# A change to a kernel

A Trainium2 kernel in Tile for eight cores. Each change is traced through the code before it is run; then its result is given, and at the end why.

## The inputs

From the reference program:

~~~python
D_MODEL = 1024
BATCH = 1
SEQ = 1024
DEPTH = 1
N_META = 16
GRID_W = 64
M_HEADS = 4
M_DV = 256
M_DK = 128
M_INNER = M_HEADS * M_DV
M_CONV = 3
M_CHUNK = 64
NA_HEADS = 8
NA_DH = 64
NA_INNER = NA_HEADS * NA_DH
NA_WIN_H_MAX = 8
NA_WIN_W = 16
NA_SEG_W = NA_WIN_W
NA_REGION_W = 2 * NA_WIN_W
N_BRANCH = 2
D_FF = 4 * D_MODEL
EPS = 1e-6
NEG_LOG_GATE = -1e9
OFF_MX = 0
OFF_MO = OFF_MX + M_INNER
OFF_MG = OFF_MO + M_INNER
OFF_Q = OFF_MG + 4 * M_HEADS
OFF_K = OFF_Q + NA_INNER
OFF_V = OFF_K + NA_INNER
OFF_G = OFF_V + NA_INNER
D_IN_PROJ = OFF_G + N_BRANCH * D_MODEL
kernel_name = "hybrid_mlstm_natten_block"
_first_inputs = setup_float32
_narrow_inputs = setup_float32
~~~

The reference program's inputs, by name, type and shape, before any split over the cores:

~~~text
x: bfloat16 [1, 1024, 1024]
meta_tokens: bfloat16 [16, 1024]
norm1_g: bfloat16 [1024]
w_in: bfloat16 [1024, 5648]
mlstm_conv_w: bfloat16 [3, 1, 1024]
mlstm_conv_b: bfloat16 [1024]
mlstm_wq: bfloat16 [4, 256, 128]
mlstm_wk: bfloat16 [4, 256, 128]
mlstm_gate_b: bfloat16 [4, 4]
mlstm_norm_g: bfloat16 [4, 256]
mlstm_skip: bfloat16 [1024]
na_q_norm_g: bfloat16 [64]
na_k_norm_g: bfloat16 [64]
na_rpb: bfloat16 [8, 15, 31]
na_meta_bias: bfloat16 [8, 16]
w_branch_a: bfloat16 [1024, 1024]
w_branch_b: bfloat16 [512, 1024]
w_out: bfloat16 [1024, 1024]
norm2_g: bfloat16 [1024]
w_ff1: bfloat16 [1024, 4096]
w_ff2: bfloat16 [4096, 1024]
~~~

## The kernel

This version passes the check below. Parts that the changes do not touch are left out, as marked.

~~~python
import numpy as np
import ml_dtypes
import concourse.bass as bass
import concourse.tile as tile
from concourse import mybir
from contextlib import ExitStack
BF = mybir.dt.bfloat16
F32 = mybir.dt.float32
ACT = mybir.ActivationFunctionType
ALU = mybir.AluOpType
AX = mybir.AxisListType
NEG = -1.0e30
RG = [list(range(8))]
OFF_O, OFF_G4, OFF_Q, OFF_K, OFF_V, OFF_G = 1024, 2048, 2064, 2576, 3088, 3600
# ... lines 15 to 46 left out
def kernel(tc: tile.TileContext, ins: dict, outs: list) -> None:
    nc = tc.nc
    pid = nc.partition_id()
    hh = pid // 2
    jj = pid % 2
    jd = pid // 4
    x = ins["x"][0]
    w_in = ins["w_in"].rearrange("(k p) n -> p k n", p=128)
    out = outs[0][0]
    ctab = nc.inline_tensor(_consts(), name="ctab")
    cbt = nc.inline_tensor(_consts_bf(), name="cbt")
    tz = nc.dram_tensor("rpb_pad", [15, 128], BF)
    with ExitStack() as es:
        P0 = es.enter_context(tc.sbuf_pool(name="P", bufs=1))
        WP = es.enter_context(tc.sbuf_pool(name="WP", bufs=11))
# ... lines 62 to 64 left out
        ps2 = es.enter_context(tc.psum_pool(name="ps2", bufs=1))
        P = fe.enter_context(tc.sbuf_pool(name="PF", bufs=1))
        T1 = fe.enter_context(tc.sbuf_pool(name="T1", bufs=1))
        T2 = fe.enter_context(tc.sbuf_pool(name="T2", bufs=2))
        def bank(dt=F32):
            return ps1.tile([128, 2048 // (4 if dt == F32 else 2)], dt, name="bk", tag="bk")
        def gbank():
            return psg.tile([128, 512], F32, name="gk", tag="gk")
        eps6 = P0.tile([128, 1], F32, name="eps6")
        nc.gpsimd.memset(eps6[:], 1e-6)
# ... lines 75 to 81 stand in the diff
        xr2 = [big((128, 4, 1024)) for _ in range(2)]
        xt = []
        def load_x(t):
# ... lines 85 to 93 stand in the diff
        nc.scalar.dma_start(out=xsm[17:18, :], in_=x[bass.ds(512 - jj, 1), :])
        load_x(1)
        w_tm = P.tile([128, 8, 196], BF, name="w_tm")
# ... lines 97 to 114 stand in the diff
        nc.sync.dma_start(out=wq[:], in_=ins["mlstm_wq"].rearrange("h (c p) d -> p (h c) d", p=128))
        nc.sync.dma_start(out=wk[:], in_=ins["mlstm_wk"].rearrange("h (c p) d -> p (h c) d", p=128))
        B2 = P.tile([128, 14, 64], BF, name="B2")
        tzap = tz[:, :]
        for half in range(2):
            src = bass.AP(tensor=tzap.tensor, offset=tzap.offset + (1 - half) * 128, ap=[[1, 64], [128, 14], [1, 64]])
            nc.sync.dma_start(out=B2[half * 64:(half + 1) * 64, :, :], in_=src)
        vrow = P.tile([22, 128], BF, name="vrow")
        nc.gpsimd.dma_start(out=vrow[8:14, :], in_=ins["mlstm_conv_w"].rearrange("w o (c p) -> (w o c) p", p=128))
        nc.gpsimd.dma_start(out=vrow[14:16, :], in_=ins["mlstm_conv_b"].rearrange("(c p) -> c p", p=128))
        for r, nm in ((20, "na_q_norm_g"), (21, "na_k_norm_g")):
            for e in range(2):
                nc.gpsimd.dma_start(out=vrow[r:r + 1, e * 64:(e + 1) * 64], in_=ins[nm].rearrange("(o d) -> o d", o=1))
        nc.gpsimd.dma_start(out=vrow[0:8, :], in_=ins["norm2_g"].rearrange("(k p) -> k p", p=128))
        nc.gpsimd.dma_start(out=vrow[16:18, :], in_=ins["mlstm_skip"].rearrange("(c p) -> c p", p=128))
        nc.gpsimd.dma_start(out=vrow[18:20, :], in_=ins["mlstm_norm_g"].rearrange("h (c p) -> (h c) p", p=128))
        gbB = P.tile([128, 4], BF, name="gbB")
        with nc.allow_non_contiguous_dma(reason="gate bias to every partition"):
            nc.gpsimd.dma_start(out=gbB[:], in_=ins["mlstm_gate_b"].rearrange("(o g) h -> o (g h)", o=1).partition_broadcast(128).rearrange("p o g -> p (o g)"))
        onesF = P.tile([128, 128], F32, name="onesF")
        nc.gpsimd.memset(onesF[:], 1.0)
        mhalf = P0.tile([128, 16], F32, name="mhalf")
        nc.gpsimd.memset(mhalf[:], -0.5)
        wav = ins["w_branch_a"].rearrange("(k p) n -> p k n", p=128)
        wbv = ins["w_branch_b"].rearrange("(k p) n -> p k n", p=128)
        wov = ins["w_out"].rearrange("(k p) n -> p k n", p=128)
        w1v = ins["w_ff1"].rearrange("(k p) n -> p k n", p=128)
        w2v = ins["w_ff2"].rearrange("(k p) n -> p k n", p=128)
        def wload(pool, src, shape=(128, 8, 512), **kw):
            t = pool.tile(list(shape), BF, **(kw or dict(name="wbig", tag="wbig")))
            nc.sync.dma_start(out=t[:], in_=src)
            return t
        xTt = [big((128, 4, 1024)) for _ in range(2)]
# ... lines 148 to 154 stand in the diff
        def rsqrt(dst, src, n, mul, eps, pp=128):
            nc.vector.tensor_scalar(dst, src, mul, eps, op0=ALU.mult, op1=ALU.add)
            powm(dst, n, pp)
        def rsqrt_act(dst, src, scale, bias, pp=128):
            nc.scalar.activation(dst, src, ACT.Sqrt, scale=scale, bias=bias)
# ... lines 160 to 166 stand in the diff
        nc.vector.tensor_copy(g1[:], ptv[:, 0:8])
        xsT = P.tile([128, 8, 18], BF, name="xsT")
        ms = P.tile([128, 8], F32, name="ms")
        epx = P.tile([128, 8], F32, name="epx")
        rsx = P.tile([128, 8], F32, name="rsx")
        ssx = P.tile([128, 9], F32, name="ssx")
# ... lines 173 to 183 stand in the diff
                else:
                    nc.vector.tensor_scalar(dst, pt[:, 512:1024], g1[:, k:k + 1], None, op0=ALU.mult)
        def x_sq(t):
            src = xt[t // 2][:, t % 2, :]
            j1 = T2.tile([128, 1024], BF, name="sqa", tag="cva")
            if t % 2 == 0:
                nc.scalar.activation(j1[:], src, ACT.Square, accum_out=ssx[:, t:t + 1])
            else:
                nc.vector.tensor_tensor_reduce(out=j1[:], in0=src, in1=src, scale=1.0, scalar=0.0, op0=ALU.mult, op1=ALU.add, accum_out=ssx[:, t:t + 1])
        def x_stats(th):
# ... lines 194 to 200 stand in the diff
        vmx = P.tile([16, 64], BF, name="vmx")
# ... lines 202 to 208 stand in the diff
            sv = st[0:pp, 0:2 * nt]
            nc.vector.tensor_reduce(out=sv, in_=sq[0:pp, 0:nt, :].rearrange("p t (g d) -> p (t g) d", d=64), axis=AX.X, op=ALU.add)
            if ep is None:
                nc.vector.tensor_scalar(sv, sv, 1.0 / 64, 1e-6, op0=ALU.mult, op1=ALU.add)
# ... lines 213 to 219 stand in the diff
                                    in1=sv.rearrange("p (t g) -> p t g", g=2).unsqueeze(3).to_broadcast([pp, nt, 2, 64]), op=ALU.mult)
            return qk
        pqs = {}
        def tm_mm(u):
            pq = gbank()
            pq3 = pq[:, 0:392].rearrange("p (t n) -> p t n", t=2)
            for t in range(2):
                o0 = (2 * u + t) * 128
# ... lines 228 to 240 stand in the diff
            for t in range(2):
                nc.tensor.transpose(ptk[0:64, t * 128:(t + 1) * 128], qk[:, t, 0:64], identB)
                nc.tensor.transpose(ptk[0:64, 256 + t * 128:256 + (t + 1) * 128], qk[:, t, 64:128], identB)
            nc.scalar.activation(qT[:, u * 256:(u + 1) * 256].rearrange("p (b c) -> p b c", c=64)[:, :, ::-1],
                                 ptk[0:64, 0:256].rearrange("p (b c) -> p b c", c=64), ACT.Copy, scale=gqs[:])
# ... lines 246 to 294 stand in the diff
            nc.tensor.matmul(pqm[0:16, 0:196], lhsT=xsT[:, k, 0:16], rhs=w_tm[:, k, :], start=(k == 0), stop=(k == 7))
# ... lines 296 to 338 stand in the diff
        nc.gpsimd.memset(LF[:], 0.0)
        nc.gpsimd.memset(LI[:], 0.0)
        nc.gpsimd.memset(LP[:], 0.0)
        nc.vector.tensor_copy(LI[:].rearrange("p (d t) -> p t d", d=2)[:, 1:9, :], gi[:, 1:9, :])
        nc.vector.tensor_tensor(out=LI[:, 0:1], in0=gi[:, 0:1, 0], in1=ct[:, C_MP:C_MP + 1], op=ALU.add)
        nc.vector.tensor_tensor(out=xmT[:, 0, 1:513], in0=pm0[:], in1=rsB[:], op=ALU.mult)
        nc.vector.scalar_tensor_tensor(out=LF[:].rearrange("p (d t) -> p t d", d=2)[:, 1:9, :], in0=gf[:, 1:9, :], scalar=0.0, in1=gt[:, 1:9, :], op0=ALU.min, op1=ALU.subtract)
        nc.vector.scalar_tensor_tensor(out=LF[0:16, 0:1], in0=gf[0:16, 0:1, 0], scalar=0.0, in1=gt[0:16, 0:1, 0], op0=ALU.min, op1=ALU.subtract)
        cs = P.tile([128, 64], F32, name="cs")
        nc.vector.tensor_tensor_scan(out=LP[:, 1:10], data0=LF[:, 0:9], data1=LF[:, 0:9], initial=0.0, op0=ALU.add, op1=ALU.bypass)
# ... lines 349 to 354 stand in the diff
            nc.tensor.matmul(pb[:, d * 32:(d + 1) * 32], lhsT=onesF[:], rhs=LP[:, d * 32:(d + 1) * 32], start=False, stop=True)
        nc.vector.tensor_tensor(out=xmT[:, 1, 1:513], in0=pm1[:], in1=rsB[:], op=ALU.mult)
        ac = P.tile([128, 64], F32, name="ac")
        nc.vector.tensor_tensor(out=ac[:], in0=LI[:], in1=pb[:, 0:64], op=ALU.subtract)
        bc = P.tile([128, 64], F32, name="bc")
        nc.scalar.activation(bc[:], pb[:, 0:64], ACT.Copy)
        def o_mm(c):
            pmt = bank()
            for k in range(8):
                nc.tensor.matmul(pmt[:], lhsT=w_o[:, k, c * 128:(c + 1) * 128], rhs=xTk(k, bass.ds(jj * 512, 512)), start=(k == 0), stop=(k == 7))
            return pmt
        oT = P.tile([128, 2, 512], BF, name="oT")
        def o_post(c, pmt):
            t = T2.tile([128, 512], F32, name="cva", tag="cva")
            nc.vector.tensor_tensor(out=t[:], in0=pmt[:], in1=rsB[:], op=ALU.mult)
            nc.scalar.activation(oT[:, c, :], t[:], ACT.Tanh, scale=0.5)
        xo = P.tile([128, 2, 512], BF, name="xo")
        xmm = P.tile([128, 2, 16], BF, name="xmm")
        def conv_mm(src, c, n):
            pc = bank()
            for w in range(3):
                nc.tensor.matmul(pc[:, 0:n], lhsT=dgw[:, 2 * w + c, :], rhs=src[:, c, w:w + n], start=(w == 0), stop=(w == 2))
            a1 = T2.tile([128, 512], F32, name="cva", tag="cva")
            nc.vector.tensor_scalar(a1[:, 0:n], pc[:, 0:n], V(14 + c), None, op0=ALU.add)
            th = T1.tile([128, 512], F32, name="cvt", tag="cvt")
            nc.scalar.activation(th[:, 0:n], a1[:, 0:n], ACT.Tanh, scale=0.5)
            return a1, th
# ... lines 382 to 387 stand in the diff
        nc.vector.tensor_copy(aR[:], par[0:64, 0:128])
        cmx = P.tile([64, 1], F32, name="cmx")
        nc.vector.tensor_reduce(out=cmx[:], in_=aR[:], axis=AX.X, op=ALU.max)
        at = conv_mm(xmT, 0, 512)
        pcm = gbank()
# ... lines 393 to 403 left out
        at = conv_mm(xmT, 1, 512)
# ... lines 405 to 426 left out
        at = [conv_mm(xms, c, 16) for c in range(1)]
        conv_fin(xmm, 0, 16, at[0])
        at = conv_mm(xms, 1, 16)
# ... lines 430 to 433 left out
        vv = P.tile([128, 5, 257], BF, name="vv")
# ... lines 435 to 475 left out
        em = P.tile([128, 8], F32, name="em")
        ao = P.tile([128, 8], F32, name="ao")
# ... lines 478 to 483 left out
        ABt = P.tile([128, 2, 512], F32, name="ABt")
        QS = 0.5 * (128 ** -0.5)
        pqq = bank()
        for c in range(2):
            nc.tensor.matmul(pqq[:], lhsT=wq[:, c, :], rhs=xo[:, c, :], start=(c == 0), stop=(c == 1))
        pkk = bank()
        for c in range(2):
            nc.tensor.matmul(pkk[:], lhsT=wk[:, c, :], rhs=xo[:, c, :], start=(c == 0), stop=(c == 1))
        for d in range(2):
            pA = gbank()
            for i in range(4):
                nc.tensor.matmul(pA[:, i * 128:(i + 1) * 128], lhsT=oh[:, d * 4 + i:d * 4 + i + 1].to_broadcast([64, 128]), rhs=A[:], start=True, stop=True)
            nc.vector.tensor_copy(ABt[:, d, :], pA[:])
        nc.scalar.activation(em[:], em[:], ACT.Exp, scale=-1.0)
        Cm = P.tile([128, 257], F32, name="Cm")
        nc.vector.tensor_scalar(Cm[:], pCm[:, 0:257], flg[:, 1:2], None, op0=ALU.mult)
        qt = P.tile([128, 512], BF, name="qt")
# ... lines 501 to 506 stand in the diff
            nc.scalar.activation(wt[:], ABt[:, d, :], ACT.Exp, scale=-1.0, bias=bnd[:, d:d + 1])
            t = P.tile([128, 512], BF, name=f"qw{d}")
            nc.vector.tensor_tensor(out=t[:], in0=qt[:], in1=wt[:], op=ALU.mult)
            qw.append(t)
        xq = P0.tile([128, 8, 128], BF, name="xq")
        xqr = P.tile([128, 128], F32, name="xqr")
        nc.gpsimd.tensor_copy(xqr[:], rsB[:].rearrange("p (a b) -> p a b", b=128)[:, bass.ds(pid % 4, 1), :].rearrange("p a b -> p (a b)"))
        for e in range(2):
            nc.gpsimd.tensor_tensor(out=xq[:, 4 * e:4 * e + 4, :], in0=xTt[e][:, :, bass.ds(pid * 128, 128)], in1=xqr[:].unsqueeze(1).to_broadcast([128, 4, 128]), op=ALU.mult)
# ... lines 516 to 518 left out
        cm = ct[:, C_CM:C_CM + 64]
# ... lines 520 to 530 left out
        for n in range(4):
            nc.gpsimd.tensor_copy(vhalf[0:64, n, :], vna[0:64, 4 + n, :])
        gT = P0.tile([128, 16, 128], BF, name="gT")
        ob = P0.tile([128, 8, 64], BF, name="ob")
        nst = {}
        def na1(u):
            r = 2 * u
            r0 = min(max(r - 4, 0), 8)
            nk = 576 if r in (4, 6, 8, 10) else 512
            n = nk + 16
            pS = ps2.tile([128, 1024], F32, name="pS", tag="pS")
            ql = qT[:, u * 128:(u + 1) * 128]
            nc.tensor.matmul(pS[:, 0:512], lhsT=ql, rhs=kT[:, 16 + r0 * 64:16 + r0 * 64 + 512], start=True, stop=True)
# ... lines 544 to 549 stand in the diff
            nc.vector.tensor_scalar(mx[:], mx[:], -1.0, None, op0=ALU.mult)
            pr = T2.tile([128, 592], BF, name="pr")
            rs = T2.tile([128, 1], F32, name="rs")
            nc.scalar.activation(pr[:, 0:n], sc[:, 0:n], ACT.Exp, bias=mx[:], accum_out=rs[:])
            nst[u] = (pr, rs, r0, nk, n)
        def na2(u):
            pr, rs, r0, nk, n = nst[u]
            nc.vector.reciprocal(rs[:], rs[:])
            pT = bank(BF)
            for b in range(4):
                nc.tensor.transpose(pT[:, b * 128:(b + 1) * 128], pr[:, b * 128:(b + 1) * 128], identB)
            m = n - 512
            nc.tensor.transpose(pT[0:m, 512:640], pr[:, 512:n], identB)
            pTs = T2.tile([128, 640], BF, name="pTs")
            nc.vector.tensor_copy(pTs[:, 0:512], pT[:, 0:512])
            nc.scalar.activation(pTs[0:m, 512:640], pT[0:m, 512:640], ACT.Copy)
            nst[u] = (pTs, rs, r0, nk, m)
        def na3(u):
            pTs, rs, r0, nk, m = nst[u]
            po = bank()
            for b in range(4):
                nc.tensor.matmul(po[:, 0:64], lhsT=pTs[:, b * 128:(b + 1) * 128], rhs=vna[:, r0 // 2 + b, :], start=(b == 0), stop=False)
            vl = vhalf[0:m, u - 2, :] if nk == 576 else vmx[:]
            nc.tensor.matmul(po[:, 0:64], lhsT=pTs[0:m, 512:640], rhs=vl, start=False, stop=True)
            nc.scalar.activation(ob[:, u, :], po[:, 0:64], ACT.Copy, scale=rs[:])
        def gates(i):
            pg = gbank()
            for n in range(2):
                nn = 2 * i + n
# ... lines 579 to 620 stand in the diff
            hs = T1.tile([128, 256], F32, name="hs")
            hss = T2.tile([128, 1], F32, name="hss")
            nc.scalar.activation(hs[:], h[:], ACT.Square, accum_out=hss[:])
            nc.gpsimd.tensor_scalar(hss[:], hss[:], 1.0 / 256, 1e-6, op0=ALU.mult, op1=ALU.add)
            powm(hss[:], 1)
            mst[tb] = (h, hss)
        def m2b(tb):
            h, hss = mst[tb]
            hn = T2.tile([128, 256], BF, name="hn")
            nc.vector.tensor_scalar(hn[:], h[:], hss[:], None, op0=ALU.mult)
            mst[tb] = hn
        def m3(tb):
            hn = mst[tb]
            pth = bank(BF)
# ... lines 635 to 691 stand in the diff
        nc.vector.tensor_scalar(gh[:, 0:2], vf[:, 18:20], 0.5, None, op0=ALU.mult)
        nc.vector.tensor_scalar(gh[:, 2:4], vf[:, 16:18], 0.25, None, op0=ALU.mult)
        zz = []
        for c in range(2):
# ... lines 696 to 709 stand in the diff
            nc.vector.scalar_tensor_tensor(out=ys[:, 0, :, c, :], in0=oT[:, c, :].rearrange("p (b t) -> p b t", b=4), scalar=1.0,
                                           in1=z[:].rearrange("p (b t) -> p b t", b=4), op0=ALU.add, op1=ALU.mult)
            nc.gpsimd.tensor_copy(ys[:, 1, :, c, :], ys[:, 0, :, c, :])
        rA = P0.tile([128, 8, 256], BF, name="rA")
        rB = P0.tile([128, 8, 64], BF, name="rB")
        with tc.collective(replica_groups=RG, shared_outs=[rA[:], rB[:]], sems=2) as cc:
# ... lines 716 to 723 stand in the diff
            cc.wait_inc(sb, ib, acquire=[rB[:]])
        gates(7)
# ... lines 726 to 728 left out
        W2 = es.enter_context(tc.sbuf_pool(name="W2", bufs=1, reuse_waits="tile"))
        x_own = W2.tile([128, 1024], BF, name="x_own")
        nc.scalar.dma_start(out=x_own[:], in_=x[bass.ds(pid * 128, 128), :])
        w1 += [wload(WP, w1v[:, :, i * 512:(i + 1) * 512]) for i in range(2, 6)]
        w1 += [wload(W2, w1v[:, :, i * 512:(i + 1) * 512], name=f"w1_{i}") for i in range(6, 8)]
        ya = W2.tile([128, 4, 256], BF, name="ya")
        nc.vector.tensor_copy(ya[:], rA[:].rearrange("p (h j) f -> p h j f", j=2)[:, :, bass.ds(jd, 1), :].rearrange("p h j f -> p h (j f)"))
        mixT = W2.tile([128, 8, 128], BF, name="mixT")
        ta_ = []
        for i in range(2):
            paa = bank()
# ... lines 740 to 748 left out
        ybT = W2.tile([128, 4, 128], BF, name="ybT")
        nc.vector.tensor_copy(ybT[:].rearrange("p a b -> p (a b)"), pyb[:])
        for i in range(2):
            pbb = bank()
# ... lines 753 to 756 left out
            nc.vector.scalar_tensor_tensor(out=tb_[:], in0=gT[:, 8 + i * 4:12 + i * 4, :].rearrange("p n t -> p (n t)"), scalar=1.0, in1=pbb[:], op0=ALU.add, op1=ALU.mult)
            nc.vector.tensor_tensor(out=mixT[:, i * 4:(i + 1) * 4, :].rearrange("p n t -> p (n t)"), in0=ta_[i][:], in1=tb_[:], op=ALU.add)
        w2 = {}
        w2s = lambda q, s: w2v[:, s * 16:(s + 1) * 16, q * 256:(q + 1) * 256]
        for i, (q, s) in enumerate([(q, s) for q in range(4) for s in range(2)]):
            if i < 5:
                w2[q, s] = wload(W2, w2s(q, s), (128, 16, 256), name=f"w2_{i}")
# ... lines 764 to 786 stand in the diff
            for n in range(4):
                for k in range(8):
                    nc.tensor.matmul(pz[:, n * 128:(n + 1) * 128], lhsT=w1[i][:, k, n * 128:(n + 1) * 128], rhs=hnT[:, k, :], start=(k == 0), stop=(k == 7))
# ... lines 790 to 792 left out
        rO2 = [W2.tile([128, 2, 8, 256], BF, name=f"rO{q}", tag=f"w1_{q + 6}") for q in range(2)]
        rO = [rO2[q // 2][:, q % 2] for q in range(4)]
        of = W2.tile([128, 4, 256], BF, name="of")
        with tc.collective(replica_groups=RG, shared_outs=rO, sems=4) as cc:
            incs = []
            for q in range(4):
# ... lines 799 to 805 stand in the diff
            nc.scalar.dma_start(out=out[:, q * 256:(q + 1) * 256].rearrange("(r p) f -> p r f", p=128), in_=rO[q])
~~~

## The check

Each version is built for the chip and then run in the instruction-level simulator with its race detector on. The run must end, and the outputs must be finite and agree with the reference within bounds. A version can fail by a data race, a semaphore race, a deadlock, NaN or inf, wrong values, a read of memory that it has not written, or a refusal by the build. The simulator fills memory that was never written with NaN and refuses most reads of bytes that still belong to an earlier tile. Tile gives a tile its slot at its first write; tiles of one tag take their slots in the order in which the code first writes them, while other ready work may be reordered; a deadlock over slots is found when the kernel is built. The race detector takes semaphore waits and drains, with what follows from them, as order. Queue order serves between TensorE's matmuls and transposes, except in the row-tile case below; on another engine it does not order a compute instruction's write after an earlier compute instruction's read, whatever the distance. It also counts as data races, when nothing orders them, two engines on one PSUM bank and 32-partition quadrant, reads included; two matmuls from different row tiles of one tiling mode into one bank and quadrant; and two Pool instructions in which different Q7 cores both read or both write the same 16 partitions, the cores being counted from each operand's start partition. A wait on an engine's compute instruction covers its earlier compute instructions. Most reads of SBUF or PSUM bytes last written under another tensor's name are refused, padding included.

## Change 1, to the kernel above

~~~diff
--- before.py
+++ after.py
@@ -75,7 +75,7 @@
         rpad = P.tile([15, 128], BF, name="rpad")
         nc.gpsimd.memset(rpad[:], 0.0)
         cb = P0.tile([128, 256], BF, name="cb")
-        nc.scalar.dma_start(out=cb[:], in_=cbt[:, :])
+        nc.sync.dma_start(out=cb[:], in_=cbt[:, :])
         identB = cb[:, 0:128]
         revB = cb[:, 128:256]
         big = lambda shape: WP.tile(list(shape), BF, name="wbig", tag="wbig")
@@ -85,9 +85,9 @@
             a = xr2[t // 2][:, (t % 2) * 2:(t % 2) * 2 + 2, :]
             nc.sync.dma_start(out=a, in_=x[t * 256:(t + 1) * 256, :].rearrange("(t p) d -> p t d", p=128))
             xt.append(a)
+        vrow1 = P.tile([8, 128], BF, name="vrow1")
+        nc.sync.dma_start(out=vrow1[:], in_=ins["norm1_g"].rearrange("(k p) -> k p", p=128))
         load_x(0)
-        vrow1 = P.tile([8, 128], BF, name="vrow1")
-        nc.scalar.dma_start(out=vrow1[:], in_=ins["norm1_g"].rearrange("(k p) -> k p", p=128))
         xsm = P.tile([18, 1024], BF, name="xsm")
         nc.scalar.dma_start(out=xsm[0:16, :], in_=ins["meta_tokens"][:, :])
         nc.scalar.dma_start(out=xsm[16:17, :], in_=x[0:1, :])
@@ -97,18 +97,18 @@
         w16 = P.tile([128, 8, 16], BF, name="w16")
         for s, off in enumerate((OFF_Q, OFF_K, OFF_V)):
             nc.sync.dma_start(out=w_tm[:, :, s * 64:(s + 1) * 64], in_=w_in[:, :, bass.ds(pid * 64 + off, 64)])
-        nc.scalar.dma_start(out=rpad[:, 48:79], in_=ins["na_rpb"][0])
+        nc.sync.dma_start(out=rpad[:, 48:79], in_=ins["na_rpb"][0])
         mbB = P.tile([128, 16], BF, name="mbB")
         nc.gpsimd.dma_start(out=mbB[:], in_=ins["na_meta_bias"][:, :].partition_broadcast(128).rearrange("p a b -> p (a b)"))
         load_x(2)
-        nc.scalar.dma_start(out=w16[:], in_=w_in[:, :, OFF_G4:OFF_G4 + 16])
+        nc.sync.dma_start(out=w16[:], in_=w_in[:, :, OFF_G4:OFF_G4 + 16])
         load_x(3)
         w_xo = big((128, 2, 8, 256))
         w_xm, w_o = w_xo[:, 0], w_xo[:, 1]
         nc.sync.dma_start(out=w_xm, in_=w_in[:, :, bass.ds(hh * 256, 256)])
         nc.sync.dma_start(out=tz[:, :], in_=rpad[:])
         ct = P0.tile([128, C_END], F32, name="ct")
-        nc.scalar.dma_start(out=ct[:], in_=ctab[:, :])
+        nc.sync.dma_start(out=ct[:], in_=ctab[:, :])
         nc.sync.dma_start(out=w_o, in_=w_in[:, :, bass.ds(hh * 256 + OFF_O, 256)])
         wq = P.tile([128, 2, 128], BF, name="wq")
         wk = P.tile([128, 2, 128], BF, name="wk")
@@ -148,7 +148,6 @@
         xTk = lambda k, sl: xTt[k // 4][:, k % 4, sl]
         wg = [wload(WP, w_in[:, :, OFF_G + i * 512:OFF_G + (i + 1) * 512]) for i in range(4)]
         wa = [wload(WP, wav[:, :, i * 512:(i + 1) * 512]) for i in range(2)]
-        warm = P.tile([128, 1], F32, name="warm")
         identF = ct[:, C_ID:C_ID + 128]
         def powm(dst, n, pp=128):
             nc.gpsimd.tensor_tensor(out=dst, in0=dst, in1=mhalf[0:pp, 0:n], op=ALU.pow)
@@ -160,7 +159,6 @@
             nc.vector.reciprocal(dst, dst)
         ms_ctx = ExitStack()
         ms_ctx.enter_context(tc.manual_schedule(engines={mybir.EngineType.PE, mybir.EngineType.Activation, mybir.EngineType.DVE}))
-        nc.scalar.activation(warm[:], eps6[:], ACT.Sqrt)
         ptv = bank(BF)
         nc.tensor.transpose(ptv[:, 0:8], vrow1[:], identB[0:8, 0:8])
         g1 = P0.tile([128, 8], F32, name="g1")
@@ -173,11 +171,13 @@
         rss = P.tile([18, 1], F32, name="rss")
         def x_blk(th, kk):
             pt = bank(BF)
+            for t in range(4):
+                T = 4 * th + t
+                for k2 in range(2):
+                    k = 2 * kk + k2
+                    nc.tensor.transpose(pt[:, k2 * 512 + t * 128:k2 * 512 + (t + 1) * 128], xt[T // 2][:, T % 2, k * 128:(k + 1) * 128], identB)
             for k2 in range(2):
                 k = 2 * kk + k2
-                for t in range(4):
-                    T = 4 * th + t
-                    nc.tensor.transpose(pt[:, k2 * 512 + t * 128:k2 * 512 + (t + 1) * 128], xt[T // 2][:, T % 2, k * 128:(k + 1) * 128], identB)
                 dst = xTk(k, slice(th * 512, (th + 1) * 512))
                 if k2 == 0:
                     nc.scalar.activation(dst, pt[:, 0:512], ACT.Copy, scale=g1[:, k:k + 1])
@@ -194,7 +194,7 @@
             hs_ = slice(4 * th, 4 * th + 4)
             nc.vector.tensor_scalar(ms[:, hs_], ssx[:, hs_], 1.0 / 1024, 1e-6, op0=ALU.mult, op1=ALU.add)
             nc.vector.tensor_scalar(epx[:, hs_], ms[:, hs_], 1e-6, None, op0=ALU.mult)
-            rsqrt_act(rsx[:, hs_], ms[:, hs_], 1.0, 0.0)
+            nc.gpsimd.tensor_tensor(out=rsx[:, hs_], in0=ms[:, hs_], in1=mhalf[:, 0:4], op=ALU.pow)
         qT = P.tile([64, 1024], BF, name="qT")
         kT = P.tile([64, 1040], BF, name="kT")
         vna = P.tile([128, 8, 64], BF, name="vna")
@@ -202,7 +202,7 @@
         vhalf = P.tile([80, 4, 64], BF, name="vhalf")
         G = P.tile([128, 9, 4], F32, name="G")
         nc.gpsimd.memset(G[:, 0, :], 0.0)
-        def qkv_post(pq, nt, pp, ep):
+        def post_a(pq, nt, pp, ep):
             sq = T2.tile([128, 2, 128], F32, name="sqq")
             nc.scalar.activation(sq[0:pp, 0:nt, :], pq[0:pp, 0:nt, 0:128], ACT.Square)
             st = T2.tile([128, 4], F32, name="stq")
@@ -213,7 +213,9 @@
             else:
                 nc.vector.scalar_tensor_tensor(out=sv.rearrange("p (t g) -> p t g", g=2), in0=sv.rearrange("p (t g) -> p t g", g=2),
                                                scalar=1.0 / 64, in1=ep.unsqueeze(2).to_broadcast([pp, nt, 2]), op0=ALU.mult, op1=ALU.add)
-            rsqrt_act(sv, sv, 1.0, 0.0)
+            powm(sv, 2 * nt, pp)
+            return sv
+        def post_b(pq, nt, pp, sv):
             qk = T2.tile([128, 2, 128], BF, name="qk")
             nc.vector.tensor_tensor(out=qk[0:pp, 0:nt, :].rearrange("p t (g d) -> p t g d", d=64),
                                     in0=pq[0:pp, 0:nt, 0:128].rearrange("p t (g d) -> p t g d", d=64),
@@ -228,13 +230,17 @@
                 for k in range(8):
                     nc.tensor.matmul(pq3[:, t, :], lhsT=xTk(k, slice(o0, o0 + 128)), rhs=w_tm[:, k, :], start=(k == 0), stop=(k == 7))
             pqs[u] = pq3
-        def tm_post(u):
+        svs = {}
+        def tm_a(u):
+            svs[u] = post_a(pqs[u], 2, 128, epx[:, 2 * u:2 * u + 2])
+        def tm_g(u):
             pq3 = pqs[u]
-            qk = qkv_post(pq3, 2, 128, epx[:, 2 * u:2 * u + 2])
+            rb = rsx[:, 2 * u:2 * u + 2].unsqueeze(2)
+            nc.vector.tensor_tensor(out=G[:, 1 + 2 * u:3 + 2 * u, :], in0=pq3[:, :, 192:196], in1=rb.to_broadcast([128, 2, 4]), op=ALU.mult)
             for t in range(2):
                 nc.scalar.activation(vna[:, 2 * u + t, :], pq3[:, t, 128:192], ACT.Copy, scale=rsx[:, 2 * u + t:2 * u + t + 1])
-            nc.vector.tensor_tensor(out=G[:, 1 + 2 * u:3 + 2 * u, :], in0=pq3[:, :, 192:196], in1=rsx[:, 2 * u:2 * u + 2].unsqueeze(2).to_broadcast([128, 2, 4]), op=ALU.mult)
-            pqs[u] = qk
+        def tm_b(u):
+            pqs[u] = post_b(pqs[u], 2, 128, svs[u])
         def tm_tr(u):
             qk = pqs[u]
             ptk = bank(BF)
@@ -246,49 +252,60 @@
             nc.vector.tensor_scalar(kT[:, 16 + u * 256:16 + (u + 1) * 256], ptk[0:64, 256:512], V(21, 64), None, op0=ALU.mult)
         for kk in range(4):
             x_blk(0, kk)
+        x_sq(0)
+        x_sq(1)
+        x_sq(2)
+        x_sq(3)
+        x_stats(0)
         ptv = bank(BF)
         nc.tensor.transpose(ptv[:, 0:22], vrow[:], identB[0:22, 0:22])
+        nc.vector.tensor_copy(w_tm[:, :, 192:196], w16[:].rearrange("p k (g h) -> p k g h", h=4)[:, :, :, bass.ds(hh, 1)].rearrange("p k g h -> p k (g h)"))
         vf = P0.tile([128, 22], F32, name="vf")
         nc.vector.tensor_copy(vf[:], ptv[:, 0:22])
         V = lambda c, p=128: vf[0:p, c:c + 1]
         gqs = P.tile([64, 1], F32, name="gqs")
         nc.vector.tensor_scalar(gqs[:], V(20, 64), 0.125, None, op0=ALU.mult)
-        nc.vector.tensor_copy(w_tm[:, :, 192:196], w16[:].rearrange("p k (g h) -> p k g h", h=4)[:, :, :, bass.ds(hh, 1)].rearrange("p k g h -> p k (g h)"))
-        dgw = P.tile([128, 6, 128], BF, name="dgw")
-        for w in range(6):
-            nc.gpsimd.tensor_scalar(dgw[:, w, :], identB, V(8 + w), None, op0=ALU.mult)
         tm_mm(0)
-        for t in range(4):
-            x_sq(t)
-        x_stats(0)
-        tm_mm(1)
+        tm_a(0)
         j1 = T2.tile([128, 1024], BF, name="sqa", tag="cva")
         nc.scalar.activation(j1[0:18, :], xsm[:], ACT.Square, accum_out=ssx[0:18, 8:9])
-        rsqrt_act(rss[:], ssx[0:18, 8:9], 1.0 / 1024, eps6[0:18, :])
-        tm_post(0)
+        rsqrt(rss[:], ssx[0:18, 8:9], 1, 1.0 / 1024, 1e-6, 18)
+        tm_mm(1)
+        x_blk(1, 0)
+        tm_a(1)
+        tm_g(0)
+        x_blk(1, 1)
+        tm_b(0)
+        x_blk(1, 2)
+        tm_g(1)
+        x_blk(1, 3)
+        tm_b(1)
         nc.vector.tensor_scalar(xsm[:], xsm[:], rss[:], None, op0=ALU.mult)
-        x_blk(1, 0)
-        x_blk(1, 1)
-        tm_post(1)
-        x_blk(1, 2)
-        x_blk(1, 3)
         tm_tr(0)
+        x_sq(4)
+        x_sq(5)
         pts = bank(BF)
         for k in range(8):
             nc.tensor.transpose(pts[:, k * 18:(k + 1) * 18], xsm[:, k * 128:(k + 1) * 128], identB[0:18, 0:18])
         nc.vector.tensor_tensor(out=xsT[:], in0=pts[:, 0:144].rearrange("p (k t) -> p k t", t=18),
                                 in1=g1[:].unsqueeze(2).to_broadcast([128, 8, 18]), op=ALU.mult)
-        for t in range(4, 8):
-            x_sq(t)
+        x_sq(6)
+        x_sq(7)
         x_stats(1)
+        tm_mm(2)
+        tm_tr(1)
+        dgw = P.tile([128, 6, 128], BF, name="dgw")
+        for w in range(6):
+            nc.vector.tensor_scalar(dgw[:, w, :], identB, V(8 + w), None, op0=ALU.mult)
+        tm_mm(3)
+        tm_a(2)
         rso = P.tile([128, 4], F32, name="rso")
         nc.vector.tensor_copy(rso[:], rsx[:, bass.ds(jj * 4, 4)])
         rsD = T1.tile([128, 4, 128], F32, name="rsD", tag="cvt")
         nc.vector.tensor_tensor(out=rsD[:], in0=identF.unsqueeze(1).to_broadcast([128, 4, 128]), in1=rso[:].unsqueeze(2).to_broadcast([128, 4, 128]), op=ALU.mult)
-        tm_mm(2)
-        tm_tr(1)
-        tm_post(2)
-        tm_mm(3)
+        xms = P.tile([128, 2, 21], BF, name="xms")
+        xmT = P.tile([128, 2, 514], BF, name="xmT")
+        nc.gpsimd.memset(xms[:], 0.0)
         pqm = bank()
         pqm3 = pqm[:, 0:196].rearrange("p (t n) -> p t n", t=1)
         for k in range(8):
@@ -296,43 +313,41 @@
         pvm = bank()
         for k in range(8):
             nc.tensor.matmul(pvm[64:80, 0:64], lhsT=xsT[:, k, 0:16], rhs=w_tm[:, k, 128:192], start=(k == 0), stop=(k == 7))
-        xms = P.tile([128, 2, 21], BF, name="xms")
-        xmT = P.tile([128, 2, 514], BF, name="xmT")
-        nc.gpsimd.memset(xms[:], 0.0)
         pms = bank()
         for c in range(2):
             for k in range(8):
                 nc.tensor.matmul(pms[:, c * 18:(c + 1) * 18], lhsT=w_xm[:, k, c * 128:(c + 1) * 128], rhs=xsT[:, k, :], start=(k == 0), stop=(k == 7))
-        tm_post(3)
+        tm_g(2)
         nc.vector.tensor_copy(G[0:16, 0, :], pqm[0:16, 192:196])
+        tm_g(3)
         nc.vector.tensor_tensor(out=G[:], in0=G[:], in1=gbB[:].unsqueeze(1).to_broadcast([128, 9, 4]), op=ALU.add)
         gt = P.tile([128, 9, 2], F32, name="gt")
         gf = G[:].rearrange("p t (d g) -> p t d g", g=2)[:, :, :, 1]
         gi = G[:].rearrange("p t (d g) -> p t d g", g=2)[:, :, :, 0]
-        qkm = qkv_post(pqm3, 1, 16, None)
-        nc.vector.tensor_copy(vmx[:], pqm[0:16, 128:192])
-        nc.vector.tensor_copy(xms[:, :, 1:19], pms[:, 0:36].rearrange("p (c t) -> p c t", c=2))
-        nc.vector.tensor_copy(vhalf[64:80, :, :], pvm[64:80, 0:64].unsqueeze(1).to_broadcast([16, 4, 64]))
-        nc.gpsimd.tensor_copy(xmT[:, :, 0:1], xms[:, :, bass.ds(jj * 2 + 16, 1)])
-        nc.gpsimd.tensor_copy(xmT[:, :, 513:514], xms[:, :, bass.ds(jj * 2 + 18, 1)])
-        tm_tr(2)
-        prs = gbank()
-        nc.tensor.matmul(prs[:], lhsT=onesF[:], rhs=rsD[:].rearrange("p a b -> p (a b)"), start=True, stop=True)
-        rsB = P.tile([128, 512], F32, name="rsB")
-        nc.scalar.activation(rsB[:], prs[:], ACT.Copy)
         nc.scalar.activation(gt[:], gf, ACT.Abs)
         nc.scalar.activation(gt[:], gt[:], ACT.Exp, scale=-1.0)
         nc.scalar.activation(gt[:], gt[:], ACT.Ln, bias=1.0)
+        tm_a(3)
+        svm = post_a(pqm3, 1, 16, None)
+        tm_b(2)
+        nc.vector.tensor_copy(xms[:, :, 1:19], pms[:, 0:36].rearrange("p (c t) -> p c t", c=2))
+        nc.gpsimd.tensor_copy(xmT[:, :, 0:1], xms[:, :, bass.ds(jj * 2 + 16, 1)])
+        nc.gpsimd.tensor_copy(xmT[:, :, 513:514], xms[:, :, bass.ds(jj * 2 + 18, 1)])
+        nc.vector.tensor_copy(vhalf[64:80, :, :], pvm[64:80, 0:64].unsqueeze(1).to_broadcast([16, 4, 64]))
+        prs = ps2.tile([128, 1024], F32, name="pS", tag="pS")[:, 0:512]
+        nc.tensor.matmul(prs, lhsT=onesF[:], rhs=rsD[:].rearrange("p a b -> p (a b)"), start=True, stop=True)
+        rsB = P.tile([128, 512], F32, name="rsB")
+        nc.scalar.activation(rsB[:], prs, ACT.Copy)
         def xm_mm(c):
             pmt = bank()
             for k in range(8):
                 nc.tensor.matmul(pmt[:], lhsT=w_xm[:, k, c * 128:(c + 1) * 128], rhs=xTk(k, bass.ds(jj * 512, 512)), start=(k == 0), stop=(k == 7))
             return pmt
         pm0 = xm_mm(0)
-        tm_tr(3)
-        ptk = bank(BF)
-        nc.tensor.transpose(ptk[0:64, 0:16], qkm[0:16, 0, 64:128], identB[0:16, 0:16])
-        nc.vector.tensor_scalar(kT[:, 0:16], ptk[0:64, 0:16], V(21, 64), None, op0=ALU.mult)
+        tm_b(3)
+        qkm = post_b(pqm3, 1, 16, svm)
+        nc.vector.tensor_copy(vmx[:], pqm[0:16, 128:192])
+        tm_tr(2)
         LF = P.tile([128, 64], F32, name="LF")
         LI = P.tile([128, 64], F32, name="LI")
         LP = P.tile([128, 64], F32, name="LP")
@@ -349,6 +364,7 @@
         nc.vector.tensor_tensor_scan(out=cs[:, 0:9], data0=LF[:, 32:41], data1=LF[:, 32:41], initial=0.0, op0=ALU.add, op1=ALU.bypass)
         nc.vector.tensor_scalar(LP[:, 32:41], cs[:, 0:9], cs[:, 8:9], -1.0, op0=ALU.subtract, op1=ALU.mult)
         pm1 = xm_mm(1)
+        tm_tr(3)
         pb = gbank()
         for d, tri in ((0, C_TF), (1, C_TB)):
             nc.tensor.matmul(pb[:, d * 32:(d + 1) * 32], lhsT=ct[:, tri:tri + 128], rhs=LF[:, d * 32:(d + 1) * 32], start=True, stop=False)
@@ -382,6 +398,9 @@
         def conv_fin(dst, c, n, at):
             nc.vector.scalar_tensor_tensor(out=dst[:, c, 0:n], in0=at[1][:, 0:n], scalar=1.0, in1=at[0][:, 0:n], op0=ALU.add, op1=ALU.mult)
         po0 = o_mm(0)
+        ptk = bank(BF)
+        nc.tensor.transpose(ptk[0:64, 0:16], qkm[0:16, 0, 64:128], identB[0:16, 0:16])
+        nc.vector.tensor_scalar(kT[:, 0:16], ptk[0:64, 0:16], V(21, 64), None, op0=ALU.mult)
         par = gbank()
         nc.tensor.transpose(par[0:64, 0:128], ac[:], identF)
         aR = P.tile([64, 128], F32, name="aR")
@@ -501,6 +520,15 @@
         nc.scalar.activation(qt[:], pqq[:], ACT.Copy, scale=QS)
         kt = P.tile([128, 512], BF, name="kt")
         nc.scalar.activation(kt[:], pkk[:], ACT.Copy, scale=0.5)
+        Et = [P.tile([128, 4, 512], BF, name=f"E{d}") for d in range(2)]
+        def e_make(i):
+            for d in range(2):
+                lo, hi = (i * 128, 512) if d == 0 else (0, (i + 1) * 128)
+                t = Et[d][:, i, :]
+                nc.scalar.activation(t[:, lo:hi], ABt[:, d, lo:hi], ACT.Exp, scale=-1.0, bias=ao[:, d * 4 + i:d * 4 + i + 1])
+                dg = t[:, i * 128:(i + 1) * 128]
+                sg = 1 if d == 0 else -1
+                nc.gpsimd.affine_select(out=dg, in_=dg, pattern=[[sg, 128]], compare_op=ALU.is_ge, fill=0.0, base=0, channel_multiplier=-sg)
         qw = []
         def qw_make(d):
             wt = P.tile([128, 512], BF, name=f"wt{d}")
@@ -544,6 +572,10 @@
             if nk == 576:
                 nc.tensor.matmul(pS[:, 512:576], lhsT=ql, rhs=kT[:, 16 + r0 * 64 + 512:16 + r0 * 64 + 576], start=True, stop=True)
             nc.tensor.matmul(pS[:, nk:n], lhsT=ql, rhs=kT[:, 0:16], start=True, stop=True)
+            nst[u] = (pS, r0, nk, n)
+        def na1b(u):
+            r = 2 * u
+            pS, r0, nk, n = nst[u]
             sc = T2.tile([128, 592], F32, name="sc")
             mx = T2.tile([128, 1], F32, name="mx")
             nc.vector.tensor_tensor_reduce(out=sc[:, 0:n], in0=pS[:, 0:n], in1=BT[r][:], scale=1.0, scalar=-3.0e38, op0=ALU.add, op1=ALU.max, accum_out=mx[:])
@@ -579,42 +611,38 @@
                 for k in range(8):
                     nc.tensor.matmul(pg[:, n * 128:(n + 1) * 128], lhsT=wg[nn // 4][:, k, (nn % 4) * 128:(nn % 4 + 1) * 128], rhs=xq[:, k, :], start=(k == 0), stop=(k == 7))
             nc.scalar.activation(gT[:, 2 * i:2 * i + 2, :], pg[:, 0:256].rearrange("p (n t) -> p n t", n=2), ACT.Tanh, scale=0.5)
-        PWt = [P.tile([128, 4, 512], BF, name=f"PW{d}") for d in range(2)]
-        Et = P.tile([128, 4, 512], BF, name="Et")
-        def s1(i):
+        def s_mm(i):
             psS = bank()
             nc.tensor.matmul(psS[:], lhsT=kt[:, i * 128:(i + 1) * 128], rhs=qt[:], start=True, stop=True)
+            return psS
+        def s_w(i, psS):
             for d in range(2):
                 lo, hi = (i * 128, 512) if d == 0 else (0, (i + 1) * 128)
-                t = Et[:, 2 * (i % 2) + d, :]
-                nc.scalar.activation(t[:, lo:hi], ABt[:, d, lo:hi], ACT.Exp, scale=-1.0, bias=ao[:, d * 4 + i:d * 4 + i + 1])
-                dg = t[:, i * 128:(i + 1) * 128]
-                sg = 1 if d == 0 else -1
-                nc.gpsimd.affine_select(out=dg, in_=dg, pattern=[[sg, 128]], compare_op=ALU.is_ge, fill=0.0, base=0, channel_multiplier=-sg)
-            return psS
-        def s2(i, psS):
-            for d in range(2):
-                lo, hi = (i * 128, 512) if d == 0 else (0, (i + 1) * 128)
-                nc.vector.tensor_tensor(out=PWt[d][:, i, lo:hi], in0=psS[:, lo:hi], in1=Et[:, 2 * (i % 2) + d, lo:hi], op=ALU.mult)
+                t = Et[d][:, i, lo:hi]
+                nc.vector.tensor_tensor(out=t, in0=psS[:, lo:hi], in1=t, op=ALU.mult)
         hT = P.tile([128, 2, 512], BF, name="hT")
         mst = {}
         def m1(tb):
             tsl = slice(tb * 128, (tb + 1) * 128)
-            h = T2.tile([128, 256], F32, name="hcur")
+            pns = []
             for d in range(2):
                 pn = bank()
                 srcs = range(0, tb + 1) if d == 0 else range(tb, 4)
                 for i in srcs:
-                    nc.tensor.matmul(pn[:, 0:257], lhsT=PWt[d][:, i, tsl], rhs=vv[:, i, :], start=(i == srcs[0]), stop=False)
+                    nc.tensor.matmul(pn[:, 0:257], lhsT=Et[d][:, i, tsl], rhs=vv[:, i, :], start=(i == srcs[0]), stop=False)
                 nc.tensor.matmul(pn[:, 0:257], lhsT=qw[d][:, tsl], rhs=CC[d][:], start=False, stop=True)
-                dn = T2.tile([128, 1], F32, name="dn")
-                nc.vector.tensor_scalar(dn[:], pn[:, 256:257], -1.0, em[:, d * 4 + tb:d * 4 + tb + 1], op0=ALU.mult, op1=ALU.max)
-                nc.vector.tensor_scalar(dn[:], pn[:, 256:257], dn[:], None, op0=ALU.max)
-                nc.vector.reciprocal(dn[:], dn[:])
-                if d == 0:
-                    nc.scalar.activation(h[:], pn[:, 0:256], ACT.Copy, scale=dn[:])
-                else:
-                    nc.vector.scalar_tensor_tensor(out=h[:], in0=pn[:, 0:256], scalar=dn[:], in1=h[:], op0=ALU.mult, op1=ALU.add)
+                pns.append(pn)
+            mst[tb] = pns
+        def m1b(tb):
+            pns = mst[tb]
+            h = T2.tile([128, 256], F32, name="hcur")
+            dn = T2.tile([128, 2], F32, name="dn")
+            for d in range(2):
+                nc.scalar.activation(dn[:, d:d + 1], pns[d][:, 256:257], ACT.Abs)
+            nc.vector.tensor_tensor(out=dn[:], in0=dn[:], in1=em[:].rearrange("p (d t) -> p d t", d=2)[:, :, tb], op=ALU.max)
+            nc.vector.reciprocal(dn[:], dn[:])
+            nc.scalar.activation(h[:], pns[0][:, 0:256], ACT.Copy, scale=dn[:, 0:1])
+            nc.vector.scalar_tensor_tensor(out=h[:], in0=pns[1][:, 0:256], scalar=dn[:, 1:2], in1=h[:], op0=ALU.mult, op1=ALU.add)
             mst[tb] = h
         def m2(tb):
             h = mst[tb]
@@ -635,57 +663,60 @@
             for c in range(2):
                 nc.tensor.transpose(pth[:, c * 128:(c + 1) * 128], hn[:, c * 128:(c + 1) * 128], identB)
             nc.scalar.activation(hT[:, :, tb * 128:(tb + 1) * 128], pth[:, 0:256].rearrange("p (c t) -> p c t", c=2), ACT.Copy)
+        e_make(0)
+        gates(0)
         na1(0)
-        b0 = s1(0)
-        b1 = s1(1)
+        b0 = s_mm(0)
+        e_make(1)
         qw_make(0)
-        s2(0, b0)
+        na1b(0)
+        b1 = s_mm(1)
+        gates(1)
+        s_w(0, b0)
+        e_make(2)
+        na1(1)
+        s_w(1, b1)
+        b0 = s_mm(2)
+        e_make(3)
+        qw_make(1)
         na2(0)
-        na1(1)
-        s2(1, b1)
-        b0 = s1(2)
-        qw_make(1)
-        gates(0)
-        b1 = s1(3)
-        s2(2, b0)
-        na3(0)
-        na2(1)
+        na1b(1)
+        b1 = s_mm(3)
+        gates(2)
+        s_w(2, b0)
         na1(2)
-        s2(3, b1)
+        s_w(3, b1)
         Cf = P.tile([128, 257], BF, name="Cf")
         Cb = P.tile([128, 257], BF, name="Cb")
         cin = rC[:, bass.ds(hh * 2 + (1 - jj), 1), :].rearrange("p o f -> p (o f)")
-        gates(1)
         nc.vector.scalar_tensor_tensor(out=Cf[:], in0=cin, scalar=flg[:, 0:1], in1=Cm[:], op0=ALU.mult, op1=ALU.add)
         nc.vector.tensor_scalar(Cb[:], cin, flg[:, 1:2], None, op0=ALU.mult)
         CC = [Cf, Cb]
-        m1(0)
-        na3(1)
-        na2(2)
-        m2(0)
-        na1(3)
-        m1(1)
-        m2b(0)
-        na3(2)
-        na2(3)
-        m2(1)
-        m3(0)
-        gates(2)
-        na1(4)
-        m1(2)
-        m2b(1)
-        na3(3)
-        na2(4)
-        m2(2)
-        m3(1)
-        gates(3)
-        na1(5)
-        m1(3)
-        m2b(2)
-        na3(4)
-        na2(5)
-        m2(3)
+        def period(u, mm=(), fin=(), sq=None, nrm=None, tr=None, g=None):
+            na2(u - 1)
+            na3(u - 2)
+            na1b(u)
+            if u < 7:
+                na1(u + 1)
+            if tr is not None:
+                m3(tr)
+            for tb in fin:
+                m1b(tb)
+            for tb in mm:
+                m1(tb)
+            if sq is not None:
+                m2(sq)
+            if nrm is not None:
+                m2b(nrm)
+            if g is not None:
+                gates(g)
+        period(2, mm=(0,), g=3)
+        period(3, fin=(0,), mm=(1,), sq=0)
+        period(4, fin=(1,), mm=(2,), sq=1, nrm=0)
+        period(5, fin=(2,), mm=(3,), sq=2, nrm=1, tr=0)
+        period(6, fin=(3,), sq=3, nrm=2, tr=1, g=4)
         m3(2)
+        m2b(3)
         ysend = P0.tile([128, 8, 256], BF, name="ysend")
         ys = ysend[:].rearrange("p (a b) (c t) -> p a b c t", a=2, c=2)
         gh = P.tile([128, 4], F32, name="gh")
@@ -696,14 +727,8 @@
             z = T2.tile([128, 512], BF, name="z")
             nc.vector.tensor_scalar(z[:], xo[:, c, :], gh[:, 2 + c:3 + c], None, op0=ALU.mult)
             zz.append(z)
-        gates(4)
-        na1(6)
-        m2b(3)
-        na3(5)
+        period(7, g=5)
         m3(3)
-        na2(6)
-        gates(5)
-        na1(7)
         for c in range(2):
             z = zz[c]
             nc.vector.scalar_tensor_tensor(out=z[:], in0=hT[:, c, :], scalar=gh[:, c:c + 1], in1=z[:], op0=ALU.mult, op1=ALU.add)
@@ -716,8 +741,8 @@
             sa, sb = cc.sems
             ia = cc.remote_dma_broadcast_einops(rA[:], ysend[:], remote_sem=sa, rearrange="R p S t -> S p R t")
             cc.wait_inc(sa, ia, acquire=[rA[:]])
+            na2(7)
             na3(6)
-            na2(7)
             gates(6)
             na3(7)
             ib = cc.remote_dma_broadcast_einops(rB[:], ob[:], remote_sem=sb, rearrange="R p S t -> S p R t")
@@ -764,23 +789,25 @@
             else:
                 w2[q, s] = wload(WP, w2s(q, s), (128, 16, 256))
         h2 = W2.tile([128, 1024], F32, name="h2")
+        h2b = W2.tile([128, 1024], BF, name="h2b")
         h2s = P0.tile([128, 4], F32, name="h2s")
-        sqj = W2.tile([128, 512], BF, name="sqj")[:]
+        sqj = W2.tile([128, 512], BF, name="sqj")
+        hnT = W2.tile([128, 8, 128], BF, name="hnT")
         for i in range(2):
+            sl = slice(i * 512, (i + 1) * 512)
             po = bank()
             for k in range(8):
                 nc.tensor.matmul(po[:], lhsT=mixT[:, k, :], rhs=wo[i][:, k, :], start=(k == 0), stop=(k == 7))
-            nc.vector.scalar_tensor_tensor(out=h2[:, i * 512:(i + 1) * 512], in0=po[:], scalar=0.5, in1=x_own[:, i * 512:(i + 1) * 512], op0=ALU.mult, op1=ALU.add)
-            nc.scalar.activation(sqj, h2[:, i * 512:(i + 1) * 512], ACT.Square, accum_out=h2s[:, i:i + 1])
+            nc.vector.scalar_tensor_tensor(out=h2b[:, sl], in0=po[:], scalar=0.5, in1=x_own[:, sl], op0=ALU.mult, op1=ALU.add)
+            nc.vector.scalar_tensor_tensor(out=h2[:, sl], in0=po[:], scalar=0.5, in1=x_own[:, sl], op0=ALU.mult, op1=ALU.add)
+            nc.scalar.activation(sqj[:], h2[:, sl], ACT.Square, accum_out=h2s[:, i:i + 1])
+            pt = bank(BF)
+            for k in range(4):
+                nc.tensor.transpose(pt[:, k * 128:(k + 1) * 128], h2b[:, (4 * i + k) * 128:(4 * i + k + 1) * 128], identB)
+            nc.vector.tensor_tensor(out=hnT[:, 4 * i:4 * i + 4, :], in0=pt[:, 0:512].rearrange("p (k t) -> p k t", k=4), in1=vf[:, 4 * i:4 * i + 4].unsqueeze(2).to_broadcast([128, 4, 128]), op=ALU.mult)
         nc.vector.tensor_tensor(out=h2s[:, 2:3], in0=h2s[:, 0:1], in1=h2s[:, 1:2], op=ALU.add)
-        rsqrt(h2s[:, 2:3], h2s[:, 2:3], 1, 1.0 / 1024, 1e-6)
-        hn2 = W2.tile([128, 1024], BF, name="hn2")
-        nc.vector.tensor_scalar(hn2[:], h2[:], h2s[:, 2:3], None, op0=ALU.mult)
-        hnT = W2.tile([128, 8, 128], BF, name="hnT")
-        pt = bank(BF)
-        for k in range(8):
-            nc.tensor.transpose(pt[:, k * 128:(k + 1) * 128], hn2[:, k * 128:(k + 1) * 128], identB)
-        nc.vector.tensor_tensor(out=hnT[:], in0=pt[:].rearrange("p (k t) -> p k t", k=8), in1=vf[:, 0:8].unsqueeze(2).to_broadcast([128, 8, 128]), op=ALU.mult)
+        nc.vector.tensor_scalar(h2s[:, 2:3], h2s[:, 2:3], 1.0 / 1024, 1e-6, op0=ALU.mult, op1=ALU.add)
+        nc.vector.reciprocal(h2s[:, 3:4], h2s[:, 2:3])
         zT = W2.tile([128, 32, 128], BF, name="zT")
         for i in range(8):
             pz = bank()
@@ -799,7 +826,7 @@
                 pf = bank()
                 for k in range(32):
                     nc.tensor.matmul(pf[:, 0:256], lhsT=zT[:, k, :], rhs=w2[q, k // 16][:, k % 16, :], start=(k == 0), stop=(k == 31))
-                nc.vector.tensor_tensor(out=of[:, q, :], in0=pf[:, 0:256], in1=h2[:, q * 256:(q + 1) * 256], op=ALU.add)
+                nc.vector.scalar_tensor_tensor(out=of[:, q, :], in0=pf[:, 0:256], scalar=h2s[:, 3:4], in1=h2[:, q * 256:(q + 1) * 256], op0=ALU.mult, op1=ALU.add)
                 inc = cc.remote_dma_broadcast_einops(rO[q], of[:, q, :], remote_sem=cc.sems[q], repeat="R p f -> S p R f")
                 cc.wait_inc(cc.sems[q], inc, acquire=[rO[q]])
         for q in range(4):
~~~

### Trace

1. The diff in order.
- cb, vrow1, rpad, w16 and ct loads move from the scalar queue to the sync queue; vrow1 is loaded before `load_x(0)`.
- `warm` and its Sqrt go.
- `x_blk` does its transposes t-outer into one `bk` bank.
- `x_stats` computes rsx with a Pool pow.
- `qkv_post` is split into `post_a` (tiles sqq, stq) and `post_b` (tile qk); `tm_post` becomes `tm_a`, `tm_g`, `tm_b`.
- The front end is reordered: dgw moves to DVE, and prs moves from `gk` to the ps2 tag `pS`.
- `tm_tr(3)` and the qkm transpose move later.
- E tiles: `Et[d]` replaces PWt and Et, through `e_make`, `s_mm`, `s_w`.
- `na1` splits into `na1` and `na1b`; `m1` splits into `m1` and `m1b`, with dn now [128, 2].
- `period` drives the middle. In the collective, `na2(7)` precedes `na3(6)`.
- The tail applies the norm after the FF: h2b is transposed, and 1/ms scales pf.

2. Moved loads. Each keeps its writer and its name: `nc.sync.dma_start(out=cb[:]` still fills cb before identB is used, and vrow1 is created just before its load. rpad's Pool memset is followed by the DMA into columns 48:79 and then by the tz store; Tile puts waits on these through the rpad tile. Closed.

3. `x_blk`. For each t and k2 it writes `pt[:, k2*512 + t*128 ...]`: t=0 gives 0 and 512, t=3 gives 384 and 896. All 1024 bf16 columns, 2048 bytes, one bank, are written before the two reads. Closed.

4. Pool pow. `in1=mhalf[:, 0:4]` lies inside [128, 16], memset to -0.5 earlier. Operands are SBUF, so Pool may read them. `powm(sv, 2 * nt, pp)` takes width 4 for nt=2 and width 2 for nt=1. `rsqrt(rss[:], ..., 18)` runs mult/add, then pow over 18 partitions from partition 0. Values are the same inverse roots. Closed.

5. Does the split keep tiles alive too long? T2 is `tc.sbuf_pool(name="T2", bufs=2)`. `post_a` makes `st = T2.tile([128, 4], F32, name="stq")`, so every call shares one tag with two slots. Its first write is `nc.vector.tensor_reduce(out=sv, ...)` on DVE. Its last reader is now the `nc.vector.tensor_tensor` in `post_b`, whose `in1=sv...to_broadcast`.
First trips: `tm_a(0)` takes slot 0 and `tm_a(1)` slot 1. `tm_b(0)` releases slot 0 and `tm_b(1)` slot 1. Both are free before `tm_a(2)`.
Later trips in code order: `tm_a(2)` takes slot 0; `tm_a(3)` takes slot 1; then `svm = post_a(pqm3, 1, 16, None)` needs a third; only after it comes `tm_b(2)`, the last reader of slot 0.

6. Can `tm_b(2)` move ahead of the svm reduce? `ms_ctx.enter_context(tc.manual_schedule(engines={...PE, ...Activation, ...DVE}))` is entered before `ptv = bank(BF)` and covers this code, so DVE is listed among engines that keep the written order. The reduce for svm and the multiply of `tm_b(2)` are both `nc.vector`. The reduce waits for a slot; the slot frees only when `post_b(2)` or `post_b(3)` has read its sv; both stand behind the reduce on DVE. `tm_b(3)` is further still, after `xm_mm(0)`. The Pool powm on sv is not the last accessor, so it frees nothing.

7. Did the earlier form have this cycle? In `qkv_post` the reduce, the rsqrt and the multiply by sv stood in one call, so each st was released before the next call's reduce. At most one was live on DVE. The three live values come from the new order.

8. Is there a third slot or another tag? The tile call carries no per-call name or `bufs`; T2's count is printed as 2. The lines that create and use st are all printed. The sv slice keeps the tile, and a slot is released only after all accessors. Nothing closes the cycle, and it does not depend on DMA timing or values.

9. qk, also T2. `tm_b(2)`, `tm_b(3)` and `qkm = post_b(...)` write three qk tiles before `tm_tr(2)`. Here the first tile's reader is a PE transpose, which stands after `xm_mm(0)` on PE and does not need qkm. DVE could wait for it without a cycle, given a free `bk` bank for ptk; pqm and pm0 are held then. The count of ps1 is in left-out lines.

10. `gk`. `tm_mm(2)` and `tm_mm(3)` hold two banks until `tm_b(2)` and `tm_b(3)`. prs uses `pS`, so it asks for no third. par and pb come after `tm_b(3)`. Its slice `[:, 0:512]` is one bank. Closed for the printed part.

11. Middle. `na1b(u)` reads pS in `period(u)` before `na1(u + 1)` rewrites the single pS slot. rs of u-2 is last read by `na3(u - 2)`, ahead of `na1b(u)`: two slots suffice. For u=7, `na2(6)`, `na3(5)`, `na1b(7)` run; `na2(7)`, `na3(6)`, `na3(7)` follow. hcur: `m1b(2)` in period 5 follows `m2b(0)` in period 4. pns(0) is freed by `m1b(0)` before `m1(1)`. max(|n|, em) equals the old two maxima; `em[...][:, :, tb]` is [128, 2]. Closed.

12. E tiles. d=0, i=3 writes columns 384:512; d=1, i=0 writes 0:128. `m1(tb)` reads d=0 only for i ≤ tb and d=1 for i ≥ tb, inside the written ranges. In-place `s_w` follows the select through Tile's waits. Closed.

13. Tail. The diff removes the early rsqrt scaling and multiplies pf by 1/ms, which suits a squared positively homogeneous activation; the activation lines are left out. Operands are legal, with one PSUM input per DVE instruction.

14. Weighing. The riskiest new access is the svm reduce into stq: three live tiles, two slots, and the releasing multiply behind it on the same fixed-order engine. It is certain on every schedule and is met while the kernel is built, ahead of any value or race. The qk wait is cross-engine and only possible trouble. The forecast is a slot deadlock.

Verdict before the run: it deadlocks (chance of passing: 6 in 100).

### Result

The version deadlocked.

~~~text
concourse.bass_interp.DeadlockException: Deadlock detected!
Tile wbig_809 (needed by I-810, InstDMACopy from kernel.py::145) is waiting for a slot of tag 'wbig' (without tag= or offset=, a tile's tag is its name) of pool 'WP' (bufs=11); all of that tag's slots are held by wbig_152, wbig_181, wbig_182, wbig_183, wbig_185, wbig_187, wbig_189, wbig_191, wbig_193, wbig_805, wbig_807.
Tile stq_525 (needed by I-526, InstTensorReduce from kernel.py::210) is waiting for a slot of tag 'stq' (without tag= or offset=, a tile's tag is its name) of pool 'T2' (bufs=2); all of that tag's slots are held by stq_459, stq_519.
If the tiles on a line above must be live at the same time, raise bufs= for their tag or give some of them another tag.
Core 0, ins I-527, InstTensorScalarPtr from kernel.py::212 deadlocked waiting for instruction I-526, InstTensorReduce from kernel.py::210 to complete in instruction I-527
Core 0, ins I-528, InstTensorTensor from kernel.py::153 deadlocked waiting for instruction I-527, InstTensorScalarPtr from kernel.py::212 to complete in instruction I-528
Core 0, ins I-530, InstTensorTensor from kernel.py::220 deadlocked waiting for instruction I-527, InstTensorScalarPtr from kernel.py::212 to start in instruction I-530
Core 0, ins I-531, InstTensorCopy from kernel.py::333 deadlocked waiting for instruction I-530, InstTensorTensor from kernel.py::220 to start in instruction I-531
Core 0, ins I-532, InstTensorCopy from kernel.py::334 deadlocked waiting for instruction I-531, InstTensorCopy from kernel.py::333 to complete in instruction I-532
Core 0, ins I-533, InstTensorCopy from kernel.py::335 deadlocked waiting for instruction I-531, InstTensorCopy from kernel.py::333 to complete in instruction I-533
Core 0, ins I-534, InstTensorCopy from kernel.py::336 deadlocked waiting for instruction I-531, InstTensorCopy from kernel.py::333 to start in instruction I-534
[cut]
~~~

## Trying a fix

Steps 5 and 6 found it. The message's `stq_525`, needed by I-526 at line 210, is the reduce of `svm`; `stq_459` and `stq_519` are the sv tiles of `tm_a(2)` and `tm_a(3)`. `tm_b(2)` has to stand ahead of that reduce.

~~~diff
--- before.py
+++ after.py
@@ -329,6 +329,6 @@
         nc.scalar.activation(gt[:], gt[:], ACT.Ln, bias=1.0)
         tm_a(3)
+        tm_b(2)
         svm = post_a(pqm3, 1, 16, None)
-        tm_b(2)
         nc.vector.tensor_copy(xms[:, :, 1:19], pms[:, 0:36].rearrange("p (c t) -> p c t", c=2))
         nc.gpsimd.tensor_copy(xmT[:, :, 0:1], xms[:, :, bass.ds(jj * 2 + 16, 1)])
~~~

`tm_b(2)` now reads the first sv ahead of the svm reduce on DVE, so at most two stq tiles are live and no space is added. The third qk tile still waits for the transposes of `tm_tr(2)`, but those are on PE and the kernel before the change had the same wait. The pending `wbig` slot should follow once DVE moves. The remaining risk is a fault hidden behind this one, in the bk banks, the middle or the tail. Chance of passing: 80 in 100.

The patched version passed the check.

The run confirms that the swap clears the slot cycle and that no second fault was hidden, in the simulator and not on a chip. The patch cures the fault and keeps the split. It gives up the written start of the `svm` reduce ahead of the multiply of `tm_b(2)` on DVE. A third stq slot or a separate tag for `svm` was another place to mend. The three-qk wait before `tm_tr(2)` did not block.

## Why change 1 failed

The deciding rule is that a tile keeps its slot until its last accessor, and that an instruction on an engine with a fixed order cannot wait for a slot which only a later instruction of that engine frees. It comes from `bufs=2`, the live range that the split lengthened, and `tc.manual_schedule` naming DVE. Before the change, `qkv_post` held reduce, rsqrt and multiply in one call, so each stq was released before the next reduce.

On a chip. The build stops while the instructions are being ordered, so no program exists and nothing reaches a chip.

The trace in hindsight. Steps 5 to 8 decided it, by the real cause. Step 9 left the qk wait open; the patched version keeps three writes on two slots before `tm_tr(2)` and passed, so that wait does not block: its release stands on PE and does not need qkm. Steps 9 and 10 rested on the left-out counts of `bk` and `gk`, and step 13 on the left-out activation lines; the pass of the patched version settles them in the simulator.

To carry over. When a helper that creates, uses and finishes with a tile is split in two, count, at every first half in the written order, the first halves whose second half has not yet been written, against the tag's `bufs`, on each engine whose order is fixed. A count above `bufs` is a deadlock only where the access that would free a slot stands behind the waiting first write on such an engine, or depends on it; where that access can run without the waiting write, as with the transposes of `tm_tr(2)`, it is a plain wait.
